# A change to a kernel

A Trainium2 kernel in raw Bass. Each change is traced through the code before it is run; then its result is given, and at the end why.

## The inputs

From the reference program:

~~~python
D_MODEL = 1024
BATCH = 1
SEQ = 512
DEPTH = 1
CHUNK = 64
N_META = 16
Q_BLOCK = 128
HEAD_DIM = 64
ROPE_DIM = HEAD_DIM // 4
ROPE_THETA = 500000.0
SB_HEADS = 8
DSA_HEADS = 8
KV_LATENT = 128
NOPE_DIM = HEAD_DIM - ROPE_DIM
IDX_HEADS = 8
IDX_DIM = 64
TOPK_MAX = 256
N_GROUPS = 4
EXP_PER_GROUP = 8
N_EXPERTS = N_GROUPS * EXP_PER_GROUP
TOP_E = 2
D_EXPERT = 512
EXPERT_BLOCK = 128
NORM_EPS = 1e-6
SB_W = SB_HEADS * HEAD_DIM
DSA_W = DSA_HEADS * HEAD_DIM
SPLITS = (SB_W, SB_W, SB_W, DSA_W, KV_LATENT, ROPE_DIM, IDX_HEADS * IDX_DIM, IDX_DIM, IDX_HEADS, D_MODEL, D_MODEL)
IN_WIDTH = 3 * SB_W + DSA_W + KV_LATENT + ROPE_DIM + IDX_HEADS * IDX_DIM + IDX_DIM + IDX_HEADS + 2 * D_MODEL
D_MIX = D_MODEL
CONV_CH = D_MIX // 2
CONV_GROUPS = 8
CONV_K = 3
N_HEADS = 8
N_KV_HEADS = 2
ATTN_WIDTH = N_HEADS * HEAD_DIM
KV_WIDTH = N_KV_HEADS * HEAD_DIM
IN_WIDTH_2 = 3 * CONV_CH + ATTN_WIDTH + 2 * KV_WIDTH
WINDOW = 128
BLOCK = 128
N_BUCKETS = 32
MAX_DISTANCE = 128
def setup_inputs(seed=0):
    out = dict(first_inputs(seed))
    for name, value in second_inputs(seed + 1).items():
        if name != "x":
            out[name + "_2"] = value
    return out
def setup_inputs(seed=0):
    import zlib
    import numpy as np
    out = dict(_drawn_inputs(seed))
    spreads = {}
    factors = {'b_group': 2.943,
     'b_router': 2.982,
     'q_norm_g_2': 4.786,
     'k_norm_g_2': 4.656,
     'sinks_2': 200.0}
    for name, (base, spread) in spreads.items():
        noise = np.random.default_rng([zlib.crc32(name.encode()), seed]).standard_normal(out[name].shape)
        drawn = base * np.exp(spread * noise) if base else spread * noise
        out[name] = jnp.asarray(drawn.astype(out[name].dtype))
    for name, factor in factors.items():
        out[name] = (out[name] * factor).astype(out[name].dtype)
    return out
~~~

## The kernel

This version passes the check below. Parts that the changes do not touch are left out, as marked.

~~~python
import numpy as np
import concourse.bass as bass
from concourse import mybir
from concourse.alu_op_type import AluOpType as ALU
from contextlib import ExitStack
from functools import partial
F32 = mybir.dt.float32
F32R = mybir.dt.float32r
U32 = mybir.dt.uint32
I32 = mybir.dt.int32
ACT = mybir.ActivationFunctionType
AX = mybir.AxisListType.X
T = 512
META = 16
TK = T + META
EPS = 1e-6
class Steps:
    def __init__(self, sem, by):
        self.sem, self.by, self.n, self.at, self.total = sem, by, 0, {}, None
# ... lines 20 to 31 left out
    def now(self):
        return self.sem, self.n
    def end(self):
        return self.sem, 1 if self.total is None else self.total
# ... lines 36 to 38 left out
    def then_inc(self, sem, value):
        return self
# ... lines 41 to 44 left out
        self.eng, self.counting, self.seen = eng, counting, {}
    def wait_ge(self, sem, value):
        if value > self.seen.get(id(sem), 0):
            self.seen[id(sem)] = value
            if not self.counting:
                self.eng.wait_ge(sem, value)
# ... lines 51 to 61 left out
        self.preload_act_table_set = self.of(eng.preload_act_table_set)
# ... lines 63 to 80 left out
        self.affine_select = self.of(eng.affine_select)
# ... lines 82 to 87 left out
RING = 4096
O_TEMP = 16384
O_XT = 40960
O_CST = 45184
O_WORK = 47360
C_ID, C_ONE, C_NEG, C_TRI, C_UP, C_TRIM, C_SEL, C_M8, C_BLK, C_IOTA, C_SWAP = (
    0, 128, 256, 384, 512, 640, 768, 1008, 1016, 1144, 1272)
C_N = 1400
# ... lines 96 to 105 left out
        self.ac = counter(name + "_act") if "ac" in has else None
        self.dv = counter(name + "_dve") if "dv" in has else None
        self.po = counter(name + "_pool") if "po" in has else None
# ... lines 109 to 113 left out
def build(nc, A, ctx):
    with nc.sbuf_tensor("arena", [128, ARENA], F32) as AR:
        pass
    PS = ctx.enter_context(nc.psum_tensor("psum", [128, 8, 512], F32))
# ... lines 118 to 124 left out
    def alias(off, words):
        if (off, words) not in names:
            with ExitStack() as before:
                if off:
                    before.enter_context(nc.sbuf_tensor(f"before_{off}_{words}", [128, off], F32))
# ... lines 130 to 134 left out
    def at(off, n):
        return AR[:, off:off + n]
    def at3(off, a, b):
        return AR[:, off:off + a * b].rearrange("p (a b) -> p a b", a=a)
    def wait_all(eng, *stages):
        for stage in stages:
            for made in stage.all():
                eng.wait_ge(*made.end())
    XT = at3(O_XT, 8, TK)
    CST = at(O_CST, C_N)
    VEC = at(O_CST + C_N, V_N)
    SMALL = O_CST + C_N + V_N
# ... lines 147 to 155 left out
    SC8 = at(SMALL + 140, 8)
    assert SMALL + 148 <= O_WORK
    OW = O_WORK
# ... lines 159 to 162 left out
    KA = at3(o, 4, TK); o += 4 * TK
    QA = at3(o, 4, T); o += 4 * T
    VA = at3(o, 4, T); o += 4 * T
    QLAT = at3(o, 8, T); o_qlat = o; o += 8 * T
    QI = at3(o, 4, T); o_qi = o; o += 4 * T
    KI = at(o, TK); o += TK
# ... lines 169 to 173 left out
    WI = at3(o, 4, 8); o += 32
    WUK = at3(o, 4, 128); o += 512
    WUV = at3(o, 8, 64); o += 512
    o_kmb = o
    KMB = at3(o, 4, 128); o += 512
    VM2 = at(o, T); o += T
    PM = at(o, T); o += T
# ... lines 181 to 188 left out
    QBN = at3(o_qlat, 4, T)
# ... lines 190 to 195 left out
    d_in, d_tab, d_zero, d_rot = (dma_counter(x) for x in ("in", "tables", "zero", "rotated"))
    ring = [dma_counter(f"ring{i}") for i in range(9)]
    def fetch(sp, slot, off, src, *name):
        sp.dma_start(out=at(off, src.shape[1] if len(src.shape) == 2 else 4096), in_=src).then_inc(*ring[slot](*name))
    FULL, XONLY = halves(TK), [(0, T)]
    def inputs_sp(sp):
        sp.dma_start(out=XT[:, :, 0:META], in_=A["metaT"].rearrange("(k p) t -> p k t", p=128)).then_inc(*d_in())
        sp.dma_start(out=XT[:, :, META:TK], in_=A["xT"].rearrange("(k p) t -> p k t", p=128)).then_inc(*d_in())
        sp.dma_start(out=CST, in_=A["cst"]).then_inc(*d_in())
        sp.dma_start(out=VEC, in_=A["vec"]).then_inc(*d_in())
        sp.dma_start(out=COS, in_=A["cos"]).then_inc(*d_tab())
        sp.dma_start(out=SIN, in_=A["sin"]).then_inc(*d_tab())
        sp.dma_start(out=WUK, in_=A["wukT"]).then_inc(*d_tab())
        sp.dma_start(out=WUV, in_=A["wuv"]).then_inc(*d_tab())
        for p in (0, 1):
            fetch(sp, p, p * RING, A["wp1"][p], "wp1", p)
        sp.wait_ge(*N1.dv["zero"])
        n0 = NX * CAP * 2 // 128
        ybt = yb.rearrange("r (a c) -> (r a) c", a=2)[64 * CAP:2 * ROWS, :]
        sp.dma_start(out=ybt[0:128 * n0, :].rearrange("(n p) c -> p n c", p=128),
                     in_=ZERO.unsqueeze(1).to_broadcast([128, n0, 512])).then_inc(*d_zero())
# ... lines 217 to 219 left out
        sp.dma_start(out=xb.rearrange("r (a c) -> (r a) c", a=2)[0:128 * nz, :].rearrange("(n p) c -> p n c", p=128),
                     in_=ZERO.unsqueeze(1).to_broadcast([128, nz, 512])).then_inc(*d_zero())
# ... lines 222 to 238 left out
    def norm_dv(dv, S, X, c0, n, U, gain, squares, r, bank):
# ... lines 240 to 251 left out
        dv.reciprocal(r[:, 0:n], r[:, 0:n]).then_inc(*S.dv("scale"))
        dv.wait_ge(*S.dv["scale"])
# ... lines 254 to 258 left out
    N1 = Stage(counter, "norm1", "pe ac dv")
    def norm1_pe(pe):
        pe.wait_ge(*d_in.end())
        norm_pe(pe, N1, SQ, TK, 0)
    def norm1_ac(ac):
        ac.wait_ge(*d_in.end())
        ac.activation(SC8, VEC[:, V_COND:V_COND + 8], ACT.Silu).then_inc(*N1.ac("cond"))
        norm_ac(ac, N1, XT, 0, TK, SQ, RN)
    def norm1_dv(dv):
        dv.wait_ge(*d_in.end())
        norm_dv(dv, N1, XT, 0, TK, UT, vec_gain(V_MIX), SQ, RN, 0)
        dv.memset(ZERO, 0.0).then_inc(*N1.dv("zero"))
    def norm1_po(po):
        po.wait_ge(*d_in.end())
    P = Stage(counter, "proj", "pe ac dv")
    UTR = [alias(2 * RING + 2112 * i, 2112) for i in range(3)] + [alias(o_kmb + 2048, 2112)]
    assert o_kmb + 2048 + 2112 <= O_XT
# ... lines 276 to 285 stand in the diff
        if j < 16:
            p = (0, 1, 3, 4)[j // 4]
            return ring2(p)[:, :, 128 * (j % 4):128 * (j % 4) + 128], ring[p % 2]["wp1", p]
        if j == 16:
            return at3(RING, 8, 136)[:, :, 0:128], ring[1]["wp1s"]
        return ring2(0)[:, :, 128 * (j - 17):128 * (j - 17) + 128], ring[0]["wp1", 5]
    def proj_sp(sp):
        for p, free in ((2, P.dv["split", 3]), (3, P.dv["split", 7]), (4, P.pe["vm"])):
            sp.wait_ge(*free)
            fetch(sp, p % 2, (p % 2) * RING, A["wp1"][p], "wp1", p)
        sp.wait_ge(*P.dv["split", 11])
        fetch(sp, 1, RING, A["wp1s"], "wp1s")
        sp.wait_ge(*P.dv["split", 15])
# ... lines 299 to 307 stand in the diff
        sp.wait_ge(*P.dv["qi", 3])
        for h in range(8):
            p0 = 64 * (h % 2) + 48
            sp.dma_start(out=QI[p0:p0 + 16, h // 2, :], in_=RI[16 * h:16 * h + 16, :]).then_inc(*d_rot())
        sp.dma_start(out=KI[48:64, :], in_=RK[0:16, :]).then_inc(*d_rot())
        sp.dma_start(out=KI[112:128, :], in_=RK[0:16, :]).then_inc(*d_rot())
    def proj_pe(pe):
        bank = [None] * 8
        def claim(*bs):
            for b in bs:
                if bank[b] is not None:
                    pe.wait_ge(*bank[b])
        def project(j, b, hs, base):
            pe.wait_ge(*P.dv["split", j])
            claim(*range(b, b + len(hs)))
            w = parts(WSP1[j % 3], 8)
            for i, (a, n) in enumerate(hs):
                for k in range(8):
                    pe.wait_ge(*P.dv["ut", k // 2])
                    u = parts(UTR[k // 2], 2)
                    for m, (x, y) in enumerate(THREE):
                        ins = pe.matmul(PS[:, b + i, 0:n], w[:, x, k, :], u[:, y, k % 2, base + a:base + a + n],
                                        k == 0 and m == 0, k == 7 and m == 2)
            ins.then_inc(*P.pe("chunk", j))
        pe.wait_ge(*N1.dv["out", 7])
# ... lines 333 to 338 left out
        pe.wait_ge(*ring[0]["wp1", 2])
# ... lines 340 to 351 left out
        bank[0] = P.dv["vm"]
# ... lines 353 to 364 left out
        bank[0] = P.ac["rb raw"]
        project(13, 4, FULL, 0)
        bank[4] = bank[5] = P.ac["kr raw"]
        swapped(P.ac["rb raw"], "rb swapped", [1], 128, XONLY, RB)
        project(14, 2, FULL, 0)
        bank[2] = bank[3] = P.ac["ckt"]
        swapped(P.ac["kr raw"], "kr swapped", [6, 7], 128, FULL, KR)
        project(15, 4, FULL, 0)
        bank[4] = bank[5] = P.ac["kin"]
# ... lines 374 to 378 left out
        bank[0] = P.dv["ckv", 0]
        pe.transpose(PS[0:16, 1, 0:128], CKT[:, 512:528], IDENT).then_inc(*P.pe("ckv", 1))
        bank[1] = P.dv["ckv", 1]
        project(16, 6, XONLY, META)
        bank[6] = P.ac["ri raw"]
        pe.wait_ge(*P.ac["kin"])
        claim(2, 3, 4, 5)
        for i, (a, n) in enumerate(FULL):
            pe.matmul(PS[0:16, 2 + i, 0:n], IDENT[:, 48:64], KI[:, a:a + n], True, True)
        swapped(P.ac["kin"], "rk swapped", [4, 5], 16, FULL, KI)
        bank[2] = bank[3] = P.dv["rk", "read"]
        claim(0)
        w = at3(RING, 8, 136)
        for i in range(4):
            for k in range(8):
                ins = pe.matmul(PS[:, 0, 8 * i:8 * i + 8], UT[:, k, META + 128 * i:META + 128 * i + 128], w[:, k, 128:136],
                                k == 0, k == 7)
        ins.then_inc(*P.pe("wi"))
# ... lines 397 to 411 stand in the diff
        def ahead(j):
            while made[0] < min(j + 3, CHUNKS):
                i = made[0]
                made[0] += 1
                raw, there = proj_raw(i)
                ac.wait_ge(*there)
                if i >= 3:
                    ac.wait_ge(*P.pe["chunk", i - 3])
# ... lines 420 to 422 left out
        ac.wait_ge(*N1.dv["out", 7])
        for k in range(4):
            ac.activation(parts(UTR[k], 2)[:, 0], UT[:, 2 * k:2 * k + 2, :], ACT.Copy).then_inc(*P.ac("ut", k))
        for j in range(4):
            ahead(j)
            if j % 2 == 0:
                ac.wait_ge(*P.pe["chunk", j])
                ac.activation(pair(KA[:, j, :]), PS[:, 2 * j:2 * j + 2, 0:264], ACT.Copy).then_inc(*P.ac("ka", j))
        for j in range(4):
            ahead(4 + j)
            if j % 2 == 0:
                ac.wait_ge(*P.pe["chunk", 4 + j])
                ac.activation(QA[:, j, :], PS[:, j, :], ACT.Copy, scale=0.125).then_inc(*P.ac("qa", j))
# ... lines 436 to 438 left out
        for j in range(4):
            ahead(8 + j)
            if j % 2 == 0:
                ac.wait_ge(*P.pe["chunk", 8 + j])
                ac.activation(QBN[:, j, :], PS[:, 1 + j, :], ACT.Copy, scale=0.125).then_inc(*P.ac("qbn", j))
        ac.wait_ge(*d_tab.end())
        ahead(12)
        ac.wait_ge(*P.pe["chunk", 12])
        ac.activation(RB, PS[:, 0, :], ACT.Copy, scale=0.125).then_inc(*P.ac("rb raw"))
        ahead(13)
        ac.wait_ge(*P.pe["chunk", 13])
        ac.activation(pair(KR), PS[:, 4:6, 0:264], ACT.Copy).then_inc(*P.ac("kr raw"))
        ahead(14)
        ac.wait_ge(*P.pe["chunk", 14])
        ac.activation(pair(CKT), PS[:, 2:4, 0:264], ACT.Copy).then_inc(*P.ac("ckt"))
        ahead(15)
        ac.wait_ge(*P.pe["chunk", 15])
        ac.activation(pair(KI), PS[:, 4:6, 0:264], ACT.Copy).then_inc(*P.ac("kin"))
        ahead(16)
        ac.wait_ge(*P.pe["chunk", 16])
        ac.wait_ge(*P.dv["vm"])
        ac.activation(RI, PS[:, 6, :], ACT.Copy).then_inc(*P.ac("ri raw"))
        for j in range(4):
# ... lines 462 to 475 stand in the diff
                i = made[0]
                made[0] += 1
                raw, there = proj_raw(i)
                v = parts(WSP1[i % 3], 8)
# ... lines 480 to 484 left out
        def rotate(name, a, b, m, n, base, out):
            nb = len(b.shape) - 1
            dv.wait_ge(*P.dv.now())
# ... lines 488 to 495 left out
        dv.wait_ge(*N1.dv["out", 7])
# ... lines 497 to 500 left out
        for j in range(4):
            ahead(j)
            if j % 2:
                dv.wait_ge(*P.pe["chunk", j])
                dv.tensor_copy(pair(KA[:, j, :]), PS[:, 2 * j:2 * j + 2, 0:264]).then_inc(*P.dv("ka", j))
        for j in range(4):
            ahead(4 + j)
            if j % 2:
                dv.wait_ge(*P.pe["chunk", 4 + j])
                dv.tensor_scalar(QA[:, j, :], PS[:, j, :], 0.125, None, ALU.mult).then_inc(*P.dv("qa", j))
# ... lines 511 to 513 left out
        dv.tensor_copy(UR.rearrange("p k (r m) -> p k r m", r=8),
                       UT[:, :, 0:META].unsqueeze(2).to_broadcast([128, 8, 8, META])).then_inc(*P.dv("ur"))
        dv.wait_ge(*P.pe["vm"])
        dv.tensor_tensor(VM.rearrange("p (h d) -> p h d", h=8), PS[:, 0, :].rearrange("p (h d) -> p h d", h=8),
                         CST[:, C_M8:C_M8 + 8].unsqueeze(2).to_broadcast([128, 8, 64]), ALU.mult).then_inc(*P.dv("vm"))
        for j in range(4):
            ahead(8 + j)
            if j % 2:
                dv.wait_ge(*P.pe["chunk", 8 + j])
                dv.tensor_scalar(QBN[:, j, :], PS[:, 1 + j, :], 0.125, None, ALU.mult).then_inc(*P.dv("qbn", j))
        dv.wait_ge(*d_tab.end())
# ... lines 525 to 529 left out
        dv.wait_ge(*d_zero.end())
# ... lines 531 to 535 left out
        rotate("rk", PS[0:16, 2:4, 0:264], PS[0:16, 4:6, 0:264], 16, TK, 0, RK)
        dv.wait_ge(*P.pe["wi"])
        dv.tensor_copy(WI, PS[:, 0, 0:32].rearrange("p (a b) -> p a b", a=4)).then_inc(*P.dv("wi"))
        ahead(17)
        rotate("ri", RI, PS[:, 7, :], 128, T, META, RI)
        for j in range(4):
# ... lines 542 to 565 stand in the diff
        return min(12, 3 * (9 + 4 * min(h, 6)) // 8)
# ... lines 567 to 583 stand in the diff
        bank = [None] * 8
        def claim(*bs):
            for b in bs:
# ... lines 587 to 605 stand in the diff
                scores(h + 1)
            for kt in (3, 2, 1, 0):
                pe.wait_ge(*S.po["keep", h, kt])
                ins = pe.matmul(region(h, kt, 128 * kt), TRI, PT[i][kt], False, kt == 3)
                for k2 in range(kt + 1, 4):
                    ins = pe.matmul(region(h, kt, 128 * k2), NEG, PT[i][k2], False, k2 == 3)
                ins.then_inc(*S.pe("later", h, kt))
                for x in AFTER[kt]:
                    bank[3 * i + x % 3 if x < 3 else 3 * i + 1] = S.ac["a", h, x]
            sel = CST[:, C_SEL + 112 - 16 * h:C_SEL + 240 - 16 * h]
            for kt in range(4):
                ins = pe.matmul(PS[:, 7, 128 * kt:T], sel, PT[i][kt], False, h == 7 and kt == 3)
            ins.then_inc(*S.pe("sel", h))
            c0, c1 = ada_done(h - 1) if h else 0, ada_done(h)
            if h < 7:
                claim(3 * i + 2)
                for c in range(c0, c1):
                    pe.wait_ge(*S.dv["ada", c])
                    for k in range(4):
                        ins = pe.matmul(PS[:, 3 * i + 2, 4 * (c - c0) + k:4 * (c - c0) + k + 1],
                                        ada_at(c)[:, 0, 128 * k:128 * k + 128], ONE[:, 0:1], False, True)
                    ins.then_inc(*S.pe("ada", c))
                bank[3 * i + 2] = S.dv["mod", h]
            if h % 2 == 0:
                claim(6)
            for kt in range(4):
                pe.wait_ge(*S.po["a", h, kt])
                ins = pe.matmul(PS[p0:p0 + 64, 6, 128 * kt:T], VA[:, kt, 64 * h:64 * h + 64], EX[i][kt], kt == 0, kt == 3)
            ins.then_inc(*S.pe("y", h))
            if h % 2 == 1:
                bank[6] = S.dv["ya", j]
        pe.wait_ge(*S.ac["meta a"])
        for j in range(4):
# ... lines 639 to 710 stand in the diff
                                 VEC[:, V_BADA + 4 * c0:V_BADA + 4 * c1], ALU.add).then_inc(*S.dv("mod", h))
            if h % 2 == 1:
                dv.wait_ge(*S.pe["y", h])
                dv.tensor_copy(YA[:, h // 2, :], PS[:, 6, :]).then_inc(*S.dv("ya", h // 2))
        for j in range(4):
            dv.wait_ge(*S.pe["meta y", j])
# ... lines 717 to 743 stand in the diff
    YB = QI
    o_va = O_TEMP + 8 * TK + 4 * TK + 4 * T
    RS = [at(o_va + TK * i, TK) for i in range(2)]
    QM = at3(o_va + 2 * TK, 4, 128)
    PB = at3(OW, 4, TK)
    PTR = at3(OW + 4 * TK, 5, 512)
    SCM = [at(OW + (4 + i) * TK + 2560, TK) for i in range(2)]
    o = OW + 6 * TK + 2560
# ... lines 752 to 754 left out
    assert o + 16 <= ARENA
# ... lines 756 to 768 left out
    def sparse_pe(pe):
        bank = [None] * 8
        made = [0]
        def claim(*bs):
            for b in bs:
                if bank[b] is not None:
                    pe.wait_ge(*bank[b])
        def gate():
# ... lines 777 to 779 left out
            pe.wait_ge(*ring[(i // 4) % 2]["gates", i // 4])
# ... lines 781 to 785 left out
        def index(n):
            nk, np_, w = keys_of(n)
            for h in range(8):
                j, p0, b = h // 2, 64 * (h % 2), 2 * (h % 2)
# ... lines 790 to 808 left out
        def latent(n, g):
            pe.wait_ge(*D.dv["p", n, g, 3])
            for k in range(n + 2):
                m = 128 if k <= n else 16
                b = 4 + k % 2
                claim(b)
# ... lines 815 to 817 left out
                bank[b] = (D.dv if k % 2 else D.ac)["pt", n, g, k]
            claim(6)
            for k in range(n + 2):
                m = 128 if k <= n else 16
                pe.wait_ge(*(D.dv if k % 2 else D.ac)["pt", n, g, k])
# ... lines 823 to 828 stand in the diff
        for n in range(4):
            if n < 3:
                index(n + 1)
                gate()
            for g in range(2):
# ... lines 834 to 839 left out
        for h in range(8):
            j, p0 = h // 2, 64 * (h % 2)
            if h % 2 == 0:
                claim(j)
            pe.matmul(PS[p0:p0 + 64, j, :], WUV[:, h, :], OLAT[:, h, :], True, True).then_inc(*D.pe("y", h))
        wait_all(pe, D)
    def sparse_ac(ac):
# ... lines 847 to 864 left out
        before = None
        for n in range(4):
            nk, _, _ = keys_of(n)
# ... lines 868 to 892 left out
    def sparse_dv(dv):
        def view(n, x):
            nk, np_, _ = keys_of(n)
            return x[:, 0:nk].rearrange("p (a b) -> p a b", a=np_)
        def scores(n):
            sc = SCM[n % 2]
            for h in range(8):
                dv.wait_ge(*D.ac["index", n, h])
                if h == 0:
                    if n > 1:
                        dv.wait_ge(*D.dv["logits", n - 2, 1, 3])
                    dv.tensor_scalar(view(n, sc), view(n, RS[0]), WI[:, n, 0:1], None, ALU.mult).then_inc(*D.dv("score", n, 0))
                else:
                    dv.wait_ge(*D.dv["score", n, h - 1])
                    dv.scalar_tensor_tensor(view(n, sc), view(n, RS[h % 2]), WI[:, n, h:h + 1], view(n, sc), ALU.mult,
                                            ALU.add).then_inc(*D.dv("score", n, h))
        def best(n):
            nk, _, _ = keys_of(n)
# ... lines 911 to 921 left out
            dv.tensor_scalar(sc[:, 0:nk], sc[:, 0:nk], -3.2e38, -1.0e30, ALU.is_gt, ALU.mult).then_inc(*D.dv("mask", n))
            dv.wait_ge(*D.dv["mask", n])
            dv.memset(sc[0:64, nk - 64:nk], -1.0e30).then_inc(*D.dv("bias", n))
            yield
        scores(0)
        for _ in best(0):
            pass
        before = None
        for n in range(4):
# ... lines 931 to 938 left out
            for g in range(2):
                for h in range(4):
                    b = 2 * (h % 2)
                    dv.wait_ge(*D.pe["logits", n, g, h])
                    dv.wait_ge(*D.dv["bias", n])
# ... lines 944 to 969 left out
        before = None
# ... lines 971 to 997 left out
    def up_sp(sp):
        fetch(sp, 4, WO[0], A["wo"][0], "wo", 0)
        sp.wait_ge(*U.dv["y", 1, 1])
        sp.dma_start(out=WGR[:, :, 0:36], in_=A["wgr"].rearrange("p (k e) -> p k e", k=8)).then_inc(*d_rt())
        sp.dma_start(out=BGR, in_=A["bgr"]).then_inc(*d_rt())
        sp.dma_start(out=SNK, in_=A["snk"]).then_inc(*d_rt())
        sp.dma_start(out=RB8[0:32, :], in_=A["relb"]).then_inc(*d_rt())
        sp.dma_start(out=HOT[0:32, :], in_=A["hot"]).then_inc(*d_rt())
        sp.dma_start(out=GFF, in_=A["gffn"]).then_inc(*d_rt())
# ... lines 1007 to 1009 left out
        sp.wait_ge(*U.pe["chunk", 7])
# ... lines 1011 to 1016 left out
        sp.wait_ge(*U.pe["chunk", 15])
    def up_pe(pe):
        for m in range(4):
# ... lines 1020 to 1022 left out
            for x in range(2):
# ... lines 1024 to 1033 left out
                ins.then_inc(*U.pe("chunk", j))
        for i in range(8):
# ... lines 1036 to 1047 left out
            ins.then_inc(*U.pe("chunk", j))
# ... lines 1049 to 1055 left out
    def up_ac(ac):
        made = [0]
        def ahead(j):
            while made[0] < min(j + 4, 16):
# ... lines 1060 to 1063 left out
                if i >= 4:
                    ac.wait_ge(*U.pe["chunk", i - 4])
# ... lines 1066 to 1132 left out
    R = Stage(counter, "route", "pe ac dv")
# ... lines 1134 to 1195 left out
        sp.dma_start(out=at(off, 4096), in_=A[MATS[i % 3]][i // 3].rearrange(ROWS_IN[i % 3], p=128)).then_inc(
            *ring[s]("expert", i))
# ... lines 1198 to 1244 left out
    def route_ac(ac):
# ... lines 1246 to 1250 left out
        for n in range(4):
            b = (4, 0, 6, 4)[n]
            ac.wait_ge(*R.pe["token", n])
            ac.activation(UTOK[:, n, :].rearrange("p (a b) -> p a b", a=2), PS[:, b:b + 2, :], ACT.Copy,
                          scale=RN4[:, n:n + 1]).then_inc(*R.ac("token", n))
# ... lines 1256 to 1394 left out
        for kt in range(4):
# ... lines 1396 to 1664 left out
        sp.dma_start(out=rs, in_=RSC).then_inc(*d_bias("rs"))
# ... lines 1666 to 1758 left out
    def final_dv(dv, ahead):
# ... lines 1760 to 1767 left out
        sums = PS[:, 0, 0:8].rearrange("p (n s) -> p s n", s=2)
# ... lines 1769 to 1779 left out
        dv.tensor_tensor(W2[:, 12:16], W2[:, 4:8], W2[:, 8:12], ALU.mult).then_inc(*FN.dv("both"))
# ... lines 1781 to 1836 left out
    def mix_pe(pe):
        final_pe(pe)
        before = [None] * 8
        def claim(b):
            if before[b] is not None:
                pe.wait_ge(*before[b])
# ... lines 1843 to 1850 left out
        def project(j, b):
            pe.wait_ge(*F.dv["w", j])
            claim(b)
            product(j, b, range(8), lambda k: HNR[k // 2], lambda k: F.dv["hn", k]).then_inc(*F.pe("chunk", j))
# ... lines 1855 to 1893 left out
        def turned(n):
            kc0, _ = width(n)
# ... lines 1896 to 1906 left out
        def values(n):
            kc0, _ = width(n)
# ... lines 1909 to 1965 left out
        before[3] = F.dv["score", 3]
# ... lines 1967 to 1974 left out
        before[0], before[1], before[2], before[6] = F.dv["mean", 3], F.dv["normed", 3], F.dv["normed", 3], F.ac["y square", 3]
# ... lines 1976 to 1993 left out
    def mix_ac(ac):
# ... lines 1995 to 2010 left out
        def exponentials(n):
            kc0, _ = width(n)
# ... lines 2013 to 2018 left out
        def turned(n):
            kc0, _ = width(n)
# ... lines 2021 to 2088 left out
    def mix_dv(dv):
# ... lines 2090 to 2127 left out
        def turned(n):
            kc0, _ = width(n)
# ... lines 2130 to 2222 left out
    hs = nc.dram_tensor("hs", [128, 8, 512], F32, kind="Internal").ap()
# ... lines 2224 to 2291 left out
        sp.dma_start(out=KEYS, in_=A["keysT"]).then_inc(*d_keys())
# ... lines 2293 to 2295 left out
        sp.dma_start(out=xs, in_=X).then_inc(*d_xs("xs"))
        sp.dma_start(out=hs, in_=H2).then_inc(*d_xs("hs"))
# ... lines 2298 to 2306 left out
        sp.dma_start(out=es[:, 0:6 * DT], in_=at(RING + 2048, 6 * DT)).then_inc(*d_es())
        sp.wait_ge(*Y.ac["out", 7])
        sp.dma_start(out=es[:, 6 * DT:8 * DT], in_=at(0, 2 * DT)).then_inc(*d_es())
    def keys_pe(pe):
        def scores(c):
            i, f = c // 4, c % 4
            pe.wait_ge(*K.ac["q", i, f])
            if i:
                pe.wait_ge(*K.ac["s", c - 4])
            if c == 0:
                pe.wait_ge(*d_keys.end())
            for n in range(4):
                ins = pe.matmul(PS[:, 4 + f, 128 * n:128 * n + 128], QP[i % 2][:, f, 128 * n:128 * n + 128],
                                KEYS[:, c, :], True, True)
            ins.then_inc(*K.pe("s", c))
# ... lines 2322 to 2353 left out
    def keys_ac(ac):
        def scores(c):
            if c > 1:
                ac.wait_ge(*K.dv["best", c - 2])
            ac.wait_ge(*K.pe["s", c])
            ac.activation(SS[c % 2], PS[:, 4 + c % 4, :].rearrange("p (a b) -> p a b", a=4), ACT.Copy).then_inc(*K.ac("s", c))
# ... lines 2360 to 2386 left out
    def keys_dv(dv):
        def own():
            dv.wait_ge(*K.dv.now())
        def sums(h):
            va, vb = SV[:, :, 2 * h, :], SV[:, :, 2 * h + 1, :]
            own()
            dv.tensor_tensor(CU[:, :, 0:16], va[:, :, 0:1].to_broadcast([128, 4, 16]), vb, ALU.add).then_inc(*K.dv())
            for a0, a1, w, c in ((1, 4, 8, 16), (4, 8, 4, 40)):
                m = a1 - a0
                dv.tensor_tensor(CU[:, :, c:c + m * w].rearrange("p n (a b) -> p n a b", a=m),
                                 va[:, :, a0:a1].unsqueeze(3).to_broadcast([128, 4, m, w]),
                                 vb[:, :, 0:w].unsqueeze(2).to_broadcast([128, 4, m, w]), ALU.add).then_inc(*K.dv())
            dv.tensor_tensor(CU[:, :, 56:64], va[:, :, 8:16], vb[:, :, 0:1].to_broadcast([128, 4, 8]), ALU.add).then_inc(*K.dv())
            return [(CU[:, n, :], CV[:, n, :], TV[:, n, h, :], TI[:, n, h, :]) for n in range(4)]
# ... lines 2401 to 2482 left out
    ROWS_OF = [at(x, 1024) for x in [o, o + 1024] + rows]
# ... lines 2484 to 2508 left out
    def gather_pe(pe):
# ... lines 2510 to 2521 left out
        for m in range(3):
            for x4 in range(QUADS_OF[m]):
# ... lines 2524 to 2533 left out
                n, step = chosen_in(q4)
                if step == TURN:
                    turn(n)
    def gather_ac(ac):
# ... lines 2538 to 2555 left out
        for m in range(3):
            for x4 in range(QUADS_OF[m]):
# ... lines 2558 to 2570 left out
                n, step = chosen_in(q4)
# ... lines 2572 to 2578 left out
    def gather_dv(dv):
# ... lines 2580 to 2661 left out
                dv.tensor_copy(IDXT.bitcast(U32), PS[:, 7, 384:512]).then_inc(*G.dv("it", 3))
# ... lines 2663 to 2665 left out
                dv.tensor_scalar(NW[:, t0:t0 + w], PS[:, 7, 256:256 + w], -1.0, None, ALU.mult).then_inc(*G.dv("it", n))
# ... lines 2667 to 2679 left out
        for _ in choice(0):
# ... lines 2681 to 2683 left out
        for m in range(3):
            for x4 in range(QUADS_OF[m]):
# ... lines 2686 to 2688 left out
                n, step = chosen_in(q4)
# ... lines 2690 to 2699 left out
    def gather_po(po):
# ... lines 2701 to 2715 left out
        for m in range(3):
            for x4 in range(QUADS_OF[m]):
# ... lines 2718 to 2720 left out
                n, step = chosen_in(q4)
# ... lines 2722 to 2740 left out
    ROWS_IN_TURN = []
# ... lines 2742 to 2755 left out
        sp.dma_start(out=at(RAW[c % 3], 2048), in_=A["uT" if kind == "u" else "v"][4 * g + a // 2]).then_inc(*ring[c % 3]("raw", c))
    def g_piece(sp, p):
        sp.dma_start(out=at(GSL[p % 2], 4 * DT), in_=gd[:, p].rearrange("p t r -> p (t r)")).then_inc(*ring[3 + p % 2]("g", p))
# ... lines 2759 to 2772 left out
        sp.dma_start(out=H2R, in_=hs[:, :, 0:DT]).then_inc(*d_hl("h"))
# ... lines 2774 to 2790 left out
        sp.dma_start(out=at(FB, 8 * DT), in_=es).then_inc(*d_first())
# ... lines 2792 to 2797 left out
        sp.dma_start(out=H2S, in_=hs[:, :, DT:512]).then_inc(*d_hrest("rest"))
        sp.dma_start(out=X, in_=xs).then_inc(*d_xl("x"))
# ... lines 2800 to 2826 left out
    def dense_po(po):
# ... lines 2828 to 2831 left out
        for i, (kind, k, c) in enumerate(ROWS_IN_TURN):
            if i < len(ROWS_OF) and QUARTER_OF[i]:
                po.wait_ge(*d_gd[0][QUARTER_OF[i]]["g", 2])
            if i >= len(ROWS_OF):
                was, before, _ = ROWS_IN_TURN[i - len(ROWS_OF)]
# ... lines 2837 to 3102 left out
def layout(i):
# ... lines 3104 to 3112 left out
    QA, KA, VA, QB, CK, KRP, QI, KI, WI, GA, GB = 0, 512, 1024, 1536, 2048, 2176, 2192, 2704, 2768, 2776, 3800
# ... lines 3114 to 3142 left out
    sel = np.zeros((128, 240), f); sel[:, 112:128] = -1
# ... lines 3144 to 3161 left out
    o["wada"] = tiles(a["w_ada_2"][0], 512)
# ... lines 3163 to 3194 left out
~~~

## The check

Each version is built for the chip and then run in the instruction-level simulator with its race detector on. The run must end, and the outputs must be finite and agree with the reference within bounds. A version can fail by a data race, a semaphore race, a deadlock, NaN or inf, wrong values, a read of memory that it has not written, or a refusal by the build. The simulator fills memory that was never written with NaN and refuses most reads of bytes that still belong to an earlier tile.

## Change 1, to the kernel above

~~~diff
--- before.py
+++ after.py
@@ -276,10 +276,12 @@
     WSP1 = [alias(o_qlat + 4 * T, 2048), alias(o_kmb, 2048), alias(OW + 6 * TK, 2048)]
     SWAP = CST[:, C_SWAP:C_SWAP + 128]
     CHUNKS = 21
+    LATENT = (4, 5, 6, 7, 0, 1, 2, 3)
     UR = at3(OW + 3 * TK, 8, 128)
     VM = at(OW + 6 * TK + 2048, T)
-    RI = at(OW, T)
-    RK = at(OW + 5 * TK, TK)
+    RI = at(2 * RING + 3 * 2112, T)
+    RK = at(2 * RING + 3 * 2112 + T, TK)
+    assert 2 * RING + 3 * 2112 + T + TK <= 4 * RING
     def ring2(p):
         return at3((p % 2) * RING, 8, 512)
     def proj_raw(j):
@@ -299,9 +301,11 @@
         fetch(sp, 0, 0, A["wp1"][5], "wp1", 5)
         sp.wait_ge(*P.dv["split", 16])
         sp.wait_ge(*P.pe["wi"])
-        fetch(sp, 1, RING, A["wada"][1], "wada", 1)
+        fetch(sp, 1, RING, A["wada"][0], "wada", 0)
         sp.wait_ge(*P.dv["split", 20])
-        fetch(sp, 0, 0, A["wada"][0], "wada", 0)
+        fetch(sp, 0, 0, A["wada"][1], "wada", 1)
+        sp.wait_ge(*P.pe["chunk", 20])
+        fetch(sp, 2, 2 * RING, A["wada"][2], "wada", 2)
         sp.wait_ge(*P.ac["kin"])
         sp.wait_ge(*P.dv["rk"])
         sp.wait_ge(*P.ac["qi", 2])
@@ -397,15 +401,25 @@
         bank[0] = P.dv["wi"]
         swapped(P.ac["ri raw"], "ri swapped", [7], 128, XONLY, RI)
         for j in range(4):
-            project(17 + j, 2 + j, XONLY, META)
-            bank[2 + j] = (P.dv if j % 2 else P.ac)["qi", j]
-        claim(*range(8))
+            if j == 3:
+                claim(0, 1, 2)
+                scores_of(pe, 0)
+            project(17 + j, 3 + j, XONLY, META)
+            bank[3 + j] = (P.dv if j % 2 else P.ac)["qi", j]
+        claim(7)
+        pe.wait_ge(*S.po["kmb"])
+        for j in range(4):
+            ins = pe.matmul(PS[:, 7, :], KMB[:, j, :], QA[:, j, :], j == 0, False)
+        ins.then_inc(*S.pe("meta"))
         pe.wait_ge(*d_tab.end())
-        for h in range(8):
+        for x, h in enumerate(LATENT):
             p0 = 64 * (h % 2)
-            ins = pe.matmul(PS[:, h, :], WUK[p0:p0 + 48, h // 2, :], QBN[p0:p0 + 48, h // 2, :], True, True)
-        ins.then_inc(*P.pe("qlat"))
-        pe.wait_ge(*d_rot.end())
+            claim(3 + x % 4)
+            pe.matmul(PS[:, 3 + x % 4, :], WUK[p0:p0 + 48, h // 2, :], QBN[p0:p0 + 48, h // 2, :], True, True).then_inc(
+                *P.pe("qlat", h))
+            bank[3 + x % 4] = (P.dv if x % 2 else P.ac)["qlat", h]
+        pe.wait_ge(*S.dv["meta"])
+        pe.matmul(PS[:, 7, :], CST[:, C_TRIM:C_TRIM + 128], PM, False, False).then_inc(*S.pe("meta later"))
         wait_all(pe, P)
     def proj_ac(ac):
         made = [0]
@@ -462,14 +476,20 @@
             ahead(17 + j)
             if j % 2 == 0:
                 ac.wait_ge(*P.pe["chunk", 17 + j])
-                ac.activation(QI[:, j, :], PS[:, 2 + j, :], ACT.Copy).then_inc(*P.ac("qi", j))
-        ac.wait_ge(*P.pe["qlat"])
-        for h in (0, 2, 4, 6):
-            ac.wait_ge(*P.dv["vm2"])
-            ac.activation(QLAT[:, h, :], PS[:, h, :], ACT.Copy).then_inc(*P.ac("qlat", h))
-        ac.wait_ge(*d_rot.end())
+                ac.activation(QI[:, j, :], PS[:, 3 + j, :], ACT.Copy).then_inc(*P.ac("qi", j))
+        ac.preload_act_table_set("natural_log_exp_and_others")
+        ac.wait_ge(*P.dv["ri"])
+        for kt in range(4):
+            weights_ac(ac, 0, kt)
+        ac.wait_ge(*S.pe["meta"])
+        softplus(ac, PS[:, 7, :], EM, "meta soft")
+        for x in (0, 2, 4, 6):
+            h = LATENT[x]
+            ac.wait_ge(*P.pe["qlat", h if h > 3 else 3])
+            ac.activation(QLAT[:, h, :], PS[:, 3 + x % 4, :], ACT.Copy).then_inc(*P.ac("qlat", h))
         wait_all(ac, P)
     def proj_dv(dv):
+        step[0] = 0
         made = [0]
         def ahead(j):
             while made[0] < min(j + 3, CHUNKS):
@@ -542,24 +562,42 @@
             ahead(17 + j)
             if j % 2:
                 dv.wait_ge(*P.pe["chunk", 17 + j])
-                dv.tensor_copy(QI[:, j, :], PS[:, 2 + j, :]).then_inc(*P.dv("qi", j))
-        dv.wait_ge(*P.pe["qlat"])
-        dv.tensor_copy(VM2, VM).then_inc(*P.dv("vm2"))
-        dv.wait_ge(*P.dv["vm2"])
-        for h in (1, 3, 5, 7):
-            dv.tensor_copy(QLAT[:, h, :], PS[:, h, :]).then_inc(*P.dv("qlat", h))
-        dv.wait_ge(*d_rot.end())
+                dv.tensor_copy(QI[:, j, :], PS[:, 3 + j, :]).then_inc(*P.dv("qi", j))
+            if j == 1:
+                dv.wait_ge(*N1.ac["cond"])
+                sums(dv, 8)
+                dv.wait_ge(*P.pe["chunk", 19])
+                dv.tensor_copy(VM2, VM).then_inc(*P.dv("vm2"))
+                for kt in range(4):
+                    weights_dv(dv, 0, kt)
+        dv.wait_ge(*S.ac["meta soft"])
+        dv.scalar_tensor_tensor(PM, PS[:, 7, :], 0.0, EM, ALU.max, ALU.add).then_inc(*S.dv("meta"))
+        for x in (1, 3, 5, 7):
+            h = LATENT[x]
+            dv.wait_ge(*P.pe["qlat", h if h > 3 else 3])
+            dv.tensor_copy(QLAT[:, h, :], PS[:, 3 + x % 4, :]).then_inc(*P.dv("qlat", h))
+        sums(dv, 7)
         wait_all(dv, P)
     def proj_po(po):
-        po.wait_ge(*d_rot.end())
+        po.wait_ge(*P.pe["chunk", 19])
+        po.memset(KMB, 0.0).then_inc(*S.po("zero"))
+        po.wait_ge(*S.po["zero"])
+        for h in range(8):
+            p0 = 64 * (h % 2)
+            ins = po.tensor_copy(KMB[p0:p0 + 64, h // 2, 16 * h:16 * h + 16], KA[p0:p0 + 64, h // 2, 0:META])
+        ins.then_inc(*S.po("kmb"))
+        po.wait_ge(*S.po["kmb"])
+        for kt in range(4):
+            po.wait_ge(*S.dv["keep", 0, kt])
+            strict(po, PT[0][kt][:, 0:128], "keep", 0, kt)
         wait_all(po, P)
     S = Stage(counter, "stick", "pe ac dv po")
     NQ = [T - 128 * kt for kt in range(4)]
     OFF = [0, 512, 896, 1152]
     def by_tile(off):
         return [at(off + OFF[kt], NQ[kt]) for kt in range(4)]
-    EX = [by_tile(OW + 1280 * i) for i in range(2)]
-    PT = [by_tile(OW + 2560 + 1280 * i) for i in range(2)]
+    EX = [by_tile(OW + 2560 * i) for i in range(2)]
+    PT = [by_tile(OW + 2560 * i + 1280) for i in range(2)]
     EM = EX[1][0]
     AFTER = {3: (), 2: (2,), 1: (3, 1), 0: (0,)}
     def ada_done(h):
@@ -567,17 +605,24 @@
     def region(h, kt, a):
         i = h % 2
         return PS[:, 3 * i + 1, 0:128] if kt == 3 else PS[:, 3 * i + kt, a:T]
+    PLACE = (1, 0, 2, 3)
     def ada_at(c):
-        return at3((c % 4) * RING, 8, 512)
+        return at3(PLACE[c % 4] * RING, 8, 512)
+    def scores_of(pe, h):
+        j, p0 = h // 2, 64 * (h % 2)
+        for kt in range(4):
+            c = META + 128 * kt
+            pe.matmul(region(h, kt, 128 * kt), KA[p0:p0 + 64, j, c:c + 128], QA[p0:p0 + 64, j, 128 * kt:T],
+                      kt < 3, False).then_inc(*S.pe("z", h, kt))
     def stick_sp(sp):
-        wait_all(sp, P)
-        for c in (2, 3):
-            fetch(sp, c, c * RING, A["wada"][c], "wada", c)
+        sp.wait_ge(*d_rot.end())
+        fetch(sp, 3, 3 * RING, A["wada"][3], "wada", 3)
         for c in range(4, 12):
             sp.wait_ge(*S.pe["ada", c - 4])
-            fetch(sp, c % 4, (c % 4) * RING, A["wada"][c], "wada", c)
+            fetch(sp, PLACE[c % 4], PLACE[c % 4] * RING, A["wada"][c], "wada", c)
+        wait_all(sp, P)
         for i in range(2):
-            sp.wait_ge(*S.pe["ada", 8 + i])
+            sp.wait_ge(*S.pe["ada", 9 - i])
             fetch(sp, i, i * RING, A["wp1"][6 + i], "gates", i)
         wait_all(sp, S)
     def stick_pe(pe):
@@ -587,19 +632,9 @@
                 if bank[b] is not None:
                     pe.wait_ge(*bank[b])
         def scores(h):
-            i, j, p0 = h % 2, h // 2, 64 * (h % 2)
+            i = h % 2
             claim(3 * i, 3 * i + 1, 3 * i + 2)
-            for kt in range(4):
-                c = META + 128 * kt
-                pe.matmul(region(h, kt, 128 * kt), KA[p0:p0 + 64, j, c:c + 128], QA[p0:p0 + 64, j, 128 * kt:T],
-                          kt < 3, False).then_inc(*S.pe("z", h, kt))
-        pe.wait_ge(*S.po["kmb"])
-        for j in range(4):
-            ins = pe.matmul(PS[:, 7, :], KMB[:, j, :], QA[:, j, :], j == 0, False)
-        ins.then_inc(*S.pe("meta"))
-        pe.wait_ge(*S.dv["meta"])
-        pe.matmul(PS[:, 7, :], CST[:, C_TRIM:C_TRIM + 128], PM, False, False).then_inc(*S.pe("meta later"))
-        scores(0)
+            scores_of(pe, h)
         for h in range(8):
             i, j, p0 = h % 2, h // 2, 64 * (h % 2)
             if h < 7:
@@ -639,72 +674,61 @@
             claim(j)
             pe.matmul(PS[:, j, :], VM2[:, 128 * j:128 * j + 128], PM, True, True).then_inc(*S.pe("meta y", j))
         wait_all(pe, S)
+    def softplus(ac, z, e, *name):
+        ac.activation(e, z, ACT.Abs).then_inc(*S.ac())
+        ac.wait_ge(*S.ac.now())
+        ac.activation(e, e, ACT.Exp, scale=-1.0).then_inc(*S.ac())
+        ac.wait_ge(*S.ac.now())
+        ac.activation(e, e, ACT.Ln, bias=1.0).then_inc(*S.ac(*name))
+    def weights_ac(ac, h, kt):
+        if h == 1 and kt == 0:
+            ac.wait_ge(*S.dv["meta"])
+        if h > 1 and kt == 0:
+            ac.wait_ge(*S.pe["y", h - 2])
+            ac.wait_ge(*S.pe["sel", h - 2])
+        ac.wait_ge(*S.pe["z", h, 3 if kt == 1 else kt])
+        if kt == 3:
+            ac.wait_ge(*S.dv["keep", h, 1])
+        softplus(ac, region(h, kt, 128 * kt), EX[h % 2][kt], "soft", h, kt)
     def stick_ac(ac):
-        def softplus(z, e, *name):
-            ac.activation(e, z, ACT.Abs).then_inc(*S.ac())
-            ac.wait_ge(*S.ac.now())
-            ac.activation(e, e, ACT.Exp, scale=-1.0).then_inc(*S.ac())
-            ac.wait_ge(*S.ac.now())
-            ac.activation(e, e, ACT.Ln, bias=1.0).then_inc(*S.ac(*name))
-        def part(h, kt):
-            if h == 1 and kt == 0:
-                ac.wait_ge(*S.dv["meta"])
-            if h > 1 and kt == 0:
-                ac.wait_ge(*S.pe["y", h - 2])
-                ac.wait_ge(*S.pe["sel", h - 2])
-            ac.wait_ge(*S.pe["z", h, 3 if kt == 1 else kt])
-            if kt == 3:
-                ac.wait_ge(*S.dv["keep", h, 1])
-            softplus(region(h, kt, 128 * kt), EX[h % 2][kt], "soft", h, kt)
-        ac.preload_act_table_set("natural_log_exp_and_others")
-        ac.wait_ge(*S.pe["meta"])
-        softplus(PS[:, 7, :], EM, "meta soft")
-        for kt in range(4):
-            part(0, kt)
         for h in range(8):
             for m, kt in enumerate((3, 2, 1, 0)):
                 if h < 7:
-                    part(h + 1, m)
+                    weights_ac(ac, h + 1, m)
                 ac.wait_ge(*S.pe["later", h, kt])
                 for x in AFTER[kt]:
                     ac.activation(EX[h % 2][x], region(h, x, 128 * x), ACT.Exp).then_inc(*S.ac("a", h, x))
         ac.wait_ge(*S.pe["sel", 7])
         ac.activation(PM, PS[:, 7, :], ACT.Exp).then_inc(*S.ac("meta a"))
         wait_all(ac, S)
+    step = [0]
+    def sums(dv, count):
+        for _ in range(count):
+            c, k = step[0] // 8, step[0] % 8
+            if c == 12:
+                return
+            step[0] += 1
+            w = ada_at(c)
+            if k == 0:
+                dv.wait_ge(*ring[PLACE[c % 4]]["wada", c])
+                dv.tensor_scalar(w[:, 0, :], w[:, 0, :], SC8[:, 0:1], None, ALU.mult).then_inc(*S.dv("ada", c, 0))
+            else:
+                dv.wait_ge(*S.dv["ada", c, k - 1])
+                dv.scalar_tensor_tensor(w[:, 0, :], w[:, k, :], SC8[:, k:k + 1], w[:, 0, :], ALU.mult, ALU.add).then_inc(
+                    *(S.dv("ada", c, k) if k < 7 else S.dv("ada", c)))
+    def weights_dv(dv, h, kt):
+        if h > 1 and kt == 0:
+            dv.wait_ge(*S.pe["y", h - 2])
+            dv.wait_ge(*S.pe["sel", h - 2])
+        dv.wait_ge(*S.ac["soft", h, kt])
+        dv.scalar_tensor_tensor(PT[h % 2][kt], region(h, kt, 128 * kt), 0.0, EX[h % 2][kt], ALU.max, ALU.add).then_inc(
+            *S.dv("keep", h, kt))
     def stick_dv(dv):
-        step = [0]
-        def ada(count):
-            for _ in range(count):
-                c, k = step[0] // 8, step[0] % 8
-                if c == 12:
-                    return
-                step[0] += 1
-                w = ada_at(c)
-                if k == 0:
-                    dv.wait_ge(*ring[c % 4]["wada", c])
-                    dv.tensor_scalar(w[:, 0, :], w[:, 0, :], SC8[:, 0:1], None, ALU.mult).then_inc(*S.dv("ada", c, 0))
-                else:
-                    dv.wait_ge(*S.dv["ada", c, k - 1])
-                    dv.scalar_tensor_tensor(w[:, 0, :], w[:, k, :], SC8[:, k:k + 1], w[:, 0, :], ALU.mult, ALU.add).then_inc(
-                        *(S.dv("ada", c, k) if k < 7 else S.dv("ada", c)))
-        def part(h, kt):
-            if h > 1 and kt == 0:
-                dv.wait_ge(*S.pe["y", h - 2])
-                dv.wait_ge(*S.pe["sel", h - 2])
-            dv.wait_ge(*S.ac["soft", h, kt])
-            dv.scalar_tensor_tensor(PT[h % 2][kt], region(h, kt, 128 * kt), 0.0, EX[h % 2][kt], ALU.max, ALU.add).then_inc(
-                *S.dv("keep", h, kt))
-            ada(3)
-        dv.wait_ge(*N1.ac["cond"])
-        dv.wait_ge(*S.ac["meta soft"])
-        dv.scalar_tensor_tensor(PM, PS[:, 7, :], 0.0, EM, ALU.max, ALU.add).then_inc(*S.dv("meta"))
-        ada(3)
-        for kt in range(4):
-            part(0, kt)
         for h in range(8):
             if h < 7:
                 for kt in range(4):
-                    part(h + 1, kt)
+                    weights_dv(dv, h + 1, kt)
+                    sums(dv, 3)
                 c0, c1 = ada_done(h - 1) if h else 0, ada_done(h)
                 dv.wait_ge(*S.pe["ada", c1 - 1])
                 dv.tensor_tensor(MOD[:, 4 * c0:4 * c1], PS[:, 3 * (h % 2) + 2, 0:4 * (c1 - c0)],
@@ -717,27 +741,18 @@
             dv.wait_ge(*S.dv["ya", j])
             dv.tensor_tensor(YA[:, j, :], YA[:, j, :], PS[:, j, :], ALU.add).then_inc(*S.dv("y", j))
         wait_all(dv, S)
+    def strict(po, x, *name):
+        po.affine_select(out=x, in_=x, pattern=[[1, 128]], compare_op=ALU.is_gt, fill=0.0,
+                         base=0, channel_multiplier=-1).then_inc(*S.po(*name))
     def stick_po(po):
-        def strict(x, *name):
-            po.affine_select(out=x, in_=x, pattern=[[1, 128]], compare_op=ALU.is_gt, fill=0.0,
-                             base=0, channel_multiplier=-1).then_inc(*S.po(*name))
-        po.memset(KMB, 0.0).then_inc(*S.po("zero"))
-        po.wait_ge(*S.po["zero"])
-        for h in range(8):
-            p0 = 64 * (h % 2)
-            ins = po.tensor_copy(KMB[p0:p0 + 64, h // 2, 16 * h:16 * h + 16], KA[p0:p0 + 64, h // 2, 0:META])
-        ins.then_inc(*S.po("kmb"))
-        for kt in range(4):
-            po.wait_ge(*S.dv["keep", 0, kt])
-            strict(PT[0][kt][:, 0:128], "keep", 0, kt)
         for h in range(8):
             for made, x in (("keep", 0), ("a", 2), ("a", 3), ("a", 1), ("keep", 1), ("a", 0), ("keep", 2), ("keep", 3)):
                 if made == "a":
                     po.wait_ge(*S.ac["a", h, x])
-                    strict(EX[h % 2][x][:, 0:128], "a", h, x)
+                    strict(po, EX[h % 2][x][:, 0:128], "a", h, x)
                 elif h < 7:
                     po.wait_ge(*S.dv["keep", h + 1, x])
-                    strict(PT[(h + 1) % 2][x][:, 0:128], "keep", h + 1, x)
+                    strict(po, PT[(h + 1) % 2][x][:, 0:128], "keep", h + 1, x)
         wait_all(po, S)
     D = Stage(counter, "sparse", "pe ac dv po")
     OLAT = at3(O_TEMP + 8 * TK, 8, T)
@@ -823,6 +838,7 @@
                 ins = pe.matmul(PS[:, 6, :], CKV[0:m, k, :], PTR[0:m, k, :], k == 0, k == n + 1)
             ins.then_inc(*D.pe("latent", n, g))
             bank[6] = D.ac["latent", n, g]
+        pe.wait_ge(*d_rot.end())
         index(0)
         gate()
         gate()
~~~

### Trace

1. Hunks in order.
- `LATENT`; `RI` moves to words 14528..15040, `RK` to 15040..15568.
- `proj_sp`: wada 0 to slot 1, wada 1 to slot 0, wada 2 to slot 2.
- `proj_pe`: chunks 17..20 in banks 3..6, head 0 scores in banks 0..2, "meta" in bank 7, qlat cycling banks 3..6; `d_rot` wait removed.
- `proj_ac`, `proj_dv`, `proj_po`: head 0 softplus, keep, strict, `EM`, `PM`, `KMB` and 15 ada steps move in; the `VM2` copy moves earlier within `proj_dv`; `d_rot` and "vm2" waits removed.
- `EX`/`PT` interleaved; `PLACE`; `stick_sp` waits reordered.
- `stick_*`: helpers hoisted, prologues removed.
- `sparse_pe`: `d_rot` wait added.

2. Ring slots. Does each fetch wait for the last reader?
- Slots 1 and 0 keep their old guards ("split" 16 with "wi"; "split" 20). `PLACE[0]=1` and `PLACE[1]=0` agree with the keys `ring[1]["wada",0]` and `ring[0]["wada",1]`.
- Slot 2 (8192..12288) covers `UTR[0]` and most of `UTR[1]`, last read by chunk 20; `sp.wait_ge(*P.pe["chunk", 20])` precedes the fetch.
- Slot 3 (12288..16384) covers the tail of `UTR[1]`, `UTR[2]` (ends 14528), `RI` and `RK`. `sp.wait_ge(*d_rot.end())` counts the ten DMAs that read them. Those follow "qi" 3, hence chunk 20 and the "ri" rotate.
- c=4 goes to slot 1 after "ada" 0; c=9 to slot 0; c=8 to slot 1; c=11 to slot 3. Gates 0 waits "ada" 9 and gates 1 waits "ada" 8, the last readers of those slots.
- One DMA is in flight per ring semaphore, so no count is ambiguous.

3. Split buffers. Chunk j reads `WSP1[j % 3]`: 18 over `QLAT` heads 4..7, 19 over `KMB`/`VM2`/`PM`, 17 and 20 at OW+3168..5216.
- The `KMB` memset and the `VM2` copy each follow a wait on "chunk" 19. `PM` comes later on VectorE. No chunk after 19 uses slot 1.
- Each is written whole under its own name before it is read: memset then "kmb"; `VM2` before `wait_all(pe, P)`.
- `VM` was written by VectorE, and `rotate` opens with `dv.wait_ge(*P.dv.now())`, which covers the copy.
- `QLAT` 4..7 is written after its own qlat matmul, later than chunk 18. The Trainium skill, PSUM page, states that matmuls complete in program order.
- `QLAT` 0..3 overlays `QBN`. Those copies wait "qlat" 3, the last of the eight matmuls, so `QBN` has no reader left.

4. Work area. `EX[0]` is OW+0..1280, `PT[0]` +1280..2560, `EM` +2560..3072. All lie below 3168, clear of chunk 20's weights.
- `EX[1]` beyond `EM` and `PT[1]` (ends +5120) are first written in `stick_*`, after `wait_all(.., P)`. `VM` starts at +5216.
- `UR` (+1584..2608) is read by TensorE for "vm", before the chunks ScalarE has awaited.
- The places of `COS`, `SIN`, `ZERO` and the rotate temporaries are left out. `ac.wait_ge(*P.dv["ri"])` puts every early write behind the last rotate and behind VectorE's `d_zero` wait. `PT[0]` inherits this through "soft". The key form matches `P.dv["rk"]`.

5. PSUM banks on TensorE.
- `claim(0, 1, 2)` waits "wi", ("ckv",1) and ("rk","read") before `scores_of(pe, 0)`.
- Chunk 17 claims bank 3 at ("rk","read"). Banks 4 and 5 are read by that same rotate, whose body is left out. Chunk 18's only printed guards for them are this wait and "kin". Chunk 19 also waits "split" 19: `ahead(17)` makes it after the rotate, on the same counter.
- Chunk 20 claims bank 6 at "ri raw".
- Can "meta" overwrite bank 7 under the "ri" rotate? `swapped` is left out. VectorE makes split 20 in `ahead(18)`, after that rotate, and `project(20)` waits for it on `P.dv`. The PSUM page gives VectorE a strict FIFO queue. That orders it.
- qlat: x=0..3 claim banks 3..6 at "qi" 0..3; x=4 claims ("qlat",4), x=7 claims ("qlat",7). Each claim names the engine that copies that bank.
- Written-bits: kt=1 starts bank 1 and clears it; kt=3 overwrites columns 0:128 without start. Between these and the "later" matmuls, starts fall only on banks 3..7. Bank 7 starts once, at "meta" j=0. The sums stay intact.
- `scores(1)` finds `bank` empty, but `wait_all(pe, P)` has covered the qlat copies in banks 3..6.

6. Readers in one bank. Bank 1: ScalarE kt=1 waits ("z",0,3), VectorE waits "soft", and ScalarE kt=3 waits ("keep",0,1). Bank 7: ScalarE after "meta", VectorE after "meta soft", TensorE after `S.dv["meta"]`. No two engines overlap.

7. Operands read earlier than before.
- `KA[:,0]` and `QA[:,0]` come from ScalarE, below "kin" on `P.ac`, which TensorE awaited. Odd j come from VectorE, below split 19.
- GpSimd reads `KA` after chunk 19, which carries both orders. It touches SBUF only.
- Its memset, copies and `strict` are separated by waits on "zero", "kmb" and "keep".
- ScalarE's qlat `Copy` after the table preload is legal: the Trainium skill, ScalarE page, puts copy in every set.

8. Deadlock, run by hand.
- VectorE at j=1: split 20, "qi" 1, eight sums (wada 0 needs only split 16 and "wi"), chunk 19, then "soft" 0..3.
- ScalarE: "qi" 0, the part of chunk 20 (waits chunk 17), "qi" 2, "ri", then "z".
- TensorE issues the scores after chunk 19 with claims already met, so "soft" and "keep" alternate freely.
- Chunk 20, "kmb", "meta", "meta soft" and `PM` follow. TensorE x=4 needs ScalarE x=0; x=5 needs VectorE x=1; x=6 and x=7 likewise. None of these copies waits on "qlat" 3.
- `sums(dv, 7)` needs wada 1, fetched after split 20.
- Steps total 8+7=15, equal to the old 3+12. Head 0 ends at 27, and `ada_done(0)` is 27//8=3. Steps 24..26 need wada 3, which needs "qi" 3, already given. No cycle appears.
- `step[0] = 0` resets the shared counter at each trace of `proj_dv`.

9. Removed waits. The `d_rot` DMAs write rows of `QI` and `KI`. The attention lines printed in `stick_*` do not touch them, and the new wait precedes `index(0)`, whose body is left out. The "vm2" waits guarded nothing that overlaps: `QLAT` lies in the `O_TEMP` area, apart from `VM` and below `VM2`.

10. Weighing. No printed line yields a race, a cycle or a stale read. The riskiest new accesses are ScalarE's early writes to `EX[0]` and `EM`, closed by `ac.wait_ge(*P.dv["ri"])`, and the wada 3 fetch over `RI`/`RK`, closed by `sp.wait_ge(*d_rot.end())`. What remains open lies in layout lines that are left out. The version is expected to pass.

Verdict before the run: it passes the check (chance of passing: 82 in 100).

### Result

The version passed the check. It also gave the right result on a Trainium2 chip.

## Why change 1 passed

A near version failed with a data race:

~~~text
RaceCondition: Serialization hazard (Pool instruction with Q7 core 0 reading SBUF partitions 64-79 then Pool instruction with Q7 core 4 reading SBUF partitions 64-79): the earlier instruction is Pool instruction #13 and engine Pool is only synchronized with Pool instructions through #5 when the current instruction issues; two Q7 cores both reading, or both writing, the same 16 SBUF partitions at the same time can corrupt data and hang the Pool engine (seen on trn2 hardware). Make the Pool engine wait for the earlier instruction's completion before it issues the current one.
Earlier instruction:
[cut]
~~~

From that version to this one:

~~~diff
--- before.py
+++ after.py
@@ -587,4 +587,5 @@
             ins = po.tensor_copy(KMB[p0:p0 + 64, h // 2, 16 * h:16 * h + 16], KA[p0:p0 + 64, h // 2, 0:META])
         ins.then_inc(*S.po("kmb"))
+        po.wait_ge(*S.po["kmb"])
         for kt in range(4):
             po.wait_ge(*S.dv["keep", 0, kt])
~~~

The weakest place was GpSimd's prologue moved into `proj_po`: eight `tensor_copy` instructions into `KMB`, then four `strict` calls on `PT[0][kt][:, 0:128]`. For odd h, `p0 = 64`. Q7 cores are counted from the operand's start partition, so core 0 reads `KA` partitions 64-79. `strict` starts at partition 0, so its core 4 reads partitions 64-79. The message gives the rule: two cores both reading, or both writing, the same 16 partitions at once can corrupt data and hang the engine, and the later instruction must wait for the earlier one's completion. The Trainium skill, GPSIMD Engine Reference, says consecutive Pool instructions are no barrier between cores.

In the near version, Pool was synchronized only through #5. #13 is likely the last copy (h=7): #5 as the memset plus eight copies gives 13. The second instruction is likely the first `strict`. `po.wait_ge(*S.po["kmb"])` closes this.

The original `stick_po` had no such line, but "keep" (0,0) followed VectorE's wait on "meta soft", then `S.pe["meta"]`, then `pe.wait_ge(*S.po["kmb"])`. After the change, `weights_dv(dv, 0, kt)` runs before "meta soft", and `scores_of(pe, 0)` precedes TensorE's "kmb" wait, so that chain is gone. The near version on a chip: not run.

The trace in hindsight. Step 7 held the deciding fact, "separated by waits on "zero", "kmb" and "keep"", but did not name the core hazard or note that "keep" no longer implies "kmb". Steps 4, 5 and 9 rested on left-out lines: the places of `COS`, `SIN`, `ZERO` and the rotate temporaries, and the bodies of `rotate`, `swapped` and `index`. The simulator pass with its race detector settles those doubts for the check; the correct result on the chip is separate evidence.

To carry over. When work is moved earlier, check whether a wait still implies the completion it used to imply through other engines.
